# A change to a kernel

A Trainium2 kernel in raw Bass. Each change is traced through the code before it is run; then its result is given, and at the end why.

## The inputs

From the reference program:

~~~python
D_MODEL = 1024
BATCH = 1
SEQ = 256
DEPTH = 1
N_DIFF_HEADS = 4
DIFF_HEAD_DIM = 64
DIFF_V_DIM = 2 * DIFF_HEAD_DIM
DIFF_WIDTH = N_DIFF_HEADS * DIFF_V_DIM
N_MLSTM_HEADS = 4
MLSTM_QK_DIM = 64
MLSTM_V_DIM = 128
MLSTM_WIDTH = N_MLSTM_HEADS * MLSTM_V_DIM
MIX_WIDTH = DIFF_WIDTH + MLSTM_WIDTH
CONV_WIDTH = 4
CHUNK = 64
Q_BLOCK = 128
D_FF = 4 * D_MODEL
ROPE_THETA = 10000.0
EPS = 1e-6
IN_SIZES = (
    N_DIFF_HEADS * 2 * DIFF_HEAD_DIM,
    N_DIFF_HEADS * 2 * DIFF_HEAD_DIM,
    DIFF_WIDTH,
    N_MLSTM_HEADS * MLSTM_QK_DIM,
    N_MLSTM_HEADS * MLSTM_QK_DIM,
    MLSTM_WIDTH,
    MLSTM_WIDTH,
    N_MLSTM_HEADS,
    N_MLSTM_HEADS,
)
IN_WIDTH = sum(IN_SIZES)
IN_OFFSETS = tuple(int(o) for o in np.cumsum(IN_SIZES)[:-1])
CONV_CH = 2 * N_MLSTM_HEADS * MLSTM_QK_DIM
DEPTH_2 = 2
N_HEADS = 16
HEAD_DIM = D_MODEL // N_HEADS
ROPE_DIM = HEAD_DIM // 4
ROPE_THETA_2 = 500000.0
ATTN_SCALE = HEAD_DIM ** -0.5
N_DIL = len(DILATED_PAIRS)
BAND_BLOCK = 128
def setup_inputs(seed=0):
    out = dict(first_inputs(seed))
    for name, value in second_inputs(seed + 1).items():
        if name != "x":
            out[name + "_2"] = value
    return out
def setup_inputs(seed=0):
    import zlib
    import numpy as np
    out = dict(_drawn_inputs(seed))
    spreads = {}
    factors = {'conv_b': 5.146,
     'b_igate': 8.0,
     'lambda_q2': 5.863,
     'lambda_k2': 8.0,
     'a_q_norm_2': 5.524,
     'a_k_norm_2': 6.022,
     'b_q_norm_2': 7.272,
     'b_k_norm_2': 7.165,
     'ffn_conv_b_2': 8.0,
     'lambda_q1': 8.0,
     'lambda_k1': 8.0}
    for name, (base, spread) in spreads.items():
        noise = np.random.default_rng([zlib.crc32(name.encode()), seed]).standard_normal(out[name].shape)
        drawn = base * np.exp(spread * noise) if base else spread * noise
        out[name] = __import__('jax').numpy.asarray(drawn.astype(out[name].dtype))
    for name, factor in factors.items():
        out[name] = (out[name] * factor).astype(out[name].dtype)
    return out
~~~

## The kernel

This version passes the check below. Parts that the changes do not touch are left out, as marked.

~~~python
from contextlib import ExitStack, contextmanager
import numpy as np
import concourse.bass as bass
import concourse.mybir as mybir
F32 = mybir.dt.float32
F32R = mybir.dt.float32r
ALU = mybir.AluOpType
ACT = mybir.ActivationFunctionType
AX = mybir.AxisListType
P = 128
S = 256
TOK = S // P
D = 1024
KT = D // P
HD = 64
SLOTS = 4
QW = 1024
# ... lines 18 to 27 left out
ROT = 16
# ... lines 29 to 39 left out
    src = np.arange(P)
# ... lines 41 to 55 left out
    row, col = np.arange(P)[:, None], np.arange(P)[None, :]
# ... lines 57 to 75 left out
    where, cols, n = {}, [], 0
    for name, a in parts.items():
        flat = np.asarray(a).reshape(P, -1)
        where[name] = (n, flat.shape[1])
# ... lines 80 to 82 left out
class Stage:
    def __init__(self, name, trips=1, uses=(), quarters=(), counts=None):
        self.name, self.trips, self.uses, self.quarters = name, trips, list(uses), list(quarters)
        self.counts = dict(counts or {})
        assert trips == 1 or len(self.quarters) % SLOTS == 0
class Plan:
# ... lines 89 to 112 left out
    def at(self, s, key, k, i=0):
        per = s.per.get(key, 0) if s.trips > 1 else 0
        v = s.base.get(key, 0) + k
        return v if per == 0 else i * per + v
    def filled(self, s, name, i=0):
        bank, n = s.use[name]
        return self.at(s, ("bank", bank), n + 1, i)
    def free(self, s, name, i=0):
        bank, n = s.use[name]
        return self.at(s, ("bank", bank), n, i)
    def slot(self, s, n):
        return (s.q0 + n) % SLOTS
    def turn(self, s, n, i=0, ahead=0):
        v = (s.q0 + n + ahead) // SLOTS
        return v if s.trips == 1 else i * (len(s.quarters) // SLOTS) + v
def up_names(tag):
# ... lines 129 to 135 stand in the diff
    return [None] * 3 + ["r2"] + [None] * 3 + ["r3"]
def row_out_uses():
    return [("r0", 0), ("r2", 2), ("r1", 1), ("r3", 3)]
# ... lines 139 to 143 left out
def make_plan():
# ... lines 145 to 152 left out
        counts={"gates": 5, "lnf": 2, "gate_w": 2, "rot": 4, "cv": 4, "ecv": 1, "mqk": 2, "dve_step": 12, "act_step": 2})
# ... lines 154 to 174 left out
    acc = [(f"acc{b}", b) for b in range(4)]
    def ffn(tag):
        up = {"cv": 4, "silu": 1, "u": 1, "uhi": 1, "ulo": 1, "dve_step": 4}
        return [
            Stage(f"ffn_{tag}_head", uses=up_names("a") + up_names("b"),
                  quarters=[None] * 3 + ["a3"] + [None] * 3 + ["b3"] + [None] * 2,
                  counts={k: 2 * v for k, v in up.items()}),
            Stage(f"ffn_{tag}_loop", trips=(U2 - 3) // 2, uses=up_names("a") + up_names("b"),
                  quarters=[None] * 3 + ["a3"] + [None] * 5 + ["b3"] + [None] * 2,
                  counts={k: 2 * v for k, v in up.items()}),
# ... lines 185 to 187 left out
    mlp_up = {"u": 1, "uhi": 1, "ulo": 1}
    stages = [
        Stage("load", counts={"dve_step": 5}),
# ... lines 191 to 203 stand in the diff
        norm_stage("norm_ffn_a", 4), *ffn("a"),
        norm_stage("norm_b"), half_b,
        turn_stage("turn_b"),
        Stage("out_b", uses=row_out_uses(), quarters=row_out_quarters()),
# ... lines 208 to 212 left out
def blocks_kernel(nc, ins, out, at_const, at_col, at_row):
    plan = make_plan()
    st = plan.stage
    at, filled, free = plan.at, plan.filled, plan.free
    with ExitStack() as ctx:
# ... lines 218 to 221 left out
        ps = ctx.enter_context(nc.psum_tensor("ps", [P, 8, 512], F32))
        w_in = sb("w_stage", [P, SLOTS, QW])
        w_hi = sb("w_hi", [P, SLOTS, QW], F32R)
        w_lo = sb("w_lo", [P, SLOTS, QW], F32R)
        x = sb("x", [P, TOK, D])
        xn = sb("xn", [P, TOK, D])
        o_sb = sb("o_sb", [P, TOK, D])
        aT_hi = sb("aT_hi", [P, KT, S], F32R)
        aT_lo = sb("aT_lo", [P, KT, S], F32R)
        u32 = sb("u32", [P, 4 * S])
        u_hi = sb("u_hi", [P, 4 * S], F32R)
        u_lo = sb("u_lo", [P, 4 * S], F32R)
        hid = sb("hid", [P, 4, S])
# ... lines 235 to 259 left out
        def col(name, j=None, n=1):
            a, w = at_col[name]
            return cols[:, a:a + w] if j is None else cols[:, a + j:a + j + n]
        def row(name):
            a, n = at_row[name]
            return rows[:, a:a + n]
# ... lines 266 to 268 left out
        def stat(name, n=1):
            if name not in cell:
                cell[name] = (sum(m for _, m in cell.values()), n)
            a, m = cell[name]
            return small[:, a:a + m]
# ... lines 274 to 279 left out
        full = [sem(f"full{b}") for b in range(8)]
        drained = [sem(f"drained{b}") for b in range(8)]
        loaded = [sem(f"loaded{q}") for q in range(SLOTS)]
        hi_done = [sem(f"hi_done{q}") for q in range(SLOTS)]
# ... lines 284 to 292 stand in the diff
        def is_drained(stg, name, i=0):
            return drained[stg.use[name][0]], filled(stg, name, i)
        def is_free(stg, name, i=0):
            return drained[stg.use[name][0]], free(stg, name, i)
        def bank(stg, name):
            return stg.use[name][0]
        def was_read(stg, n, i):
            by = stg.released[n]
            if isinstance(by, str):
# ... lines 302 to 310 stand in the diff
                yield 0
            else:
                with eng.Fori(0, stg.trips) as i:
                    yield i
# ... lines 315 to 322 stand in the diff
                self.eng.wait_ge(s[self.key], at(self.stg, self.key, self.n, self.i))
            def leave(self):
                want = self.stg.per.get(self.key, 0)
                assert self.n == want, f"{self.stg.name} {self.key}: {self.n} increments, {want} in the plan"
# ... lines 327 to 439 left out
                u["tiles"] = u["tok"] + 1
# ... lines 441 to 449 left out
        def _(pe):
            def await_weights(stg, n, i):
                slot = plan.slot(stg, n)
                pe.wait_ge(lo_done[slot], plan.turn(stg, n, i) + 1)
                return slot
            def signal(stg, n, ins_):
                by = stg.released[n]
                if not isinstance(by, str):
                    ins_.then_inc(used[by[0][1]], 1)
            def dense_rows(stg, i, n0, names, turned=None, tiles=range(KT)):
                for k in tiles:
                    q, kk = divmod(k, 2)
                    slot = await_weights(stg, n0 + q, i)
                    if turned:
                        pe.wait_ge(*is_drained(st[turned], f"t{k}"))
                    wh, wl = (w[:, slot, kk * 512:(kk + 1) * 512] for w in (w_hi, w_lo))
                    for t in range(TOK):
                        o = ps[:, bank(stg, names[t]), :]
                        if k == 0:
                            pe.wait_ge(*is_free(stg, names[t], i))
                        ah, al = (a[:, k, t * P:(t + 1) * P] for a in (aT_hi, aT_lo))
                        pe.matmul(o, ah, wh, start=(k == 0), stop=False)
                        pe.matmul(o, ah, wl, start=False, stop=False)
                        last = pe.matmul(o, al, wh, start=False, stop=(k == KT - 1))
                        if k == KT - 1:
                            last.then_inc(full[bank(stg, names[t])], 1)
                    if kk == 1 and q < 3:
                        signal(stg, n0 + q, last)
            def dense_cols(stg, i, n0, names, turned=None):
                for q in range(4):
                    slot = await_weights(stg, n0 + q, i)
                    for kk in range(2):
# ... lines 482 to 484 left out
                        for f in range(4):
                            c0 = kk * 512 + f * P
                            wh, wl = (w[:, slot, c0:c0 + P] for w in (w_hi, w_lo))
                            o = ps[:, bank(stg, names[f]), 0:S]
                            if k == 0:
                                pe.wait_ge(*is_free(stg, names[f], i))
                            pe.matmul(o, wh, aT_hi[:, k, :], start=(k == 0), stop=False)
                            pe.matmul(o, wh, aT_lo[:, k, :], start=False, stop=False)
                            last = pe.matmul(o, wl, aT_hi[:, k, :], start=False, stop=(k == KT - 1))
                            if k == KT - 1:
# ... lines 495 to 501 stand in the diff
                        ah, al = (u[:, f * S + t * P:f * S + (t + 1) * P] for u in (u_hi, u_lo))
# ... lines 503 to 523 stand in the diff
                        elif order == "in":
                            m = const("perm_in")
                            o = o.rearrange("p (r t c) -> p r t c", t=TOK, c=8)[:, :, t, :]
                        else:
# ... lines 528 to 537 stand in the diff
                for u in range(n + 2):
                    if u < n:
                        un = units[u]
                        b = bank(stg, f"s{u}")
                        pe.wait_ge(*is_free(stg, f"s{u}", i))
# ... lines 543 to 550 left out
                        for t in range(units[v]["tiles"]):
# ... lines 552 to 604 left out
            for u in range(n + 2):
# ... lines 606 to 635 left out
                    for t in range(units[v]["tiles"]):
# ... lines 637 to 647 left out
                if h >= 1 and not odd and h <= NH1:
# ... lines 649 to 654 left out
                    pe.matmul(ps[:, 6, 256:385], w[:, 2 * P:3 * P], vm(1)[:, g, 0:129],
                              start=False, stop=True).then_inc(full[6], 1)
            pe.wait_ge(s["osq"], at(S_, "osq", 3))
            turn(st["turn_mix"], o_sb, None)
# ... lines 659 to 665 stand in the diff
                pe.wait_ge(s["ulo"], at(stg, "ulo", n, i))
            A4, B4 = [f"a{f}" for f in range(4)], [f"b{f}" for f in range(4)]
            S_ = st["mlp_head"]
            dense_cols(S_, 0, 0, A4, "norm_mlp")
# ... lines 670 to 673 left out
            with trips(pe, S_) as i:
                dense_cols(S_, i, 0, A4)
                await_hidden(S_, 0, i)
# ... lines 677 to 683 stand in the diff
                    dense_rows(S_, i, n, (f"q{g}0", f"q{g}1"), turned if g == 0 else None)
                    dense_rows(S_, i, n + 4, (f"k{g}0", f"k{g}1"))
                    turn_heads(S_, (f"qt{g}0", f"qt{g}1"), i, 4 * g + 2)
                    dense_rows(S_, i, n + 8, (f"v{g}0", f"v{g}1"))
# ... lines 688 to 691 left out
            def ffn(tag):
# ... lines 693 to 699 left out
                with trips(pe, S_) as i:
# ... lines 701 to 705 left out
                    down(S_, i, 10, range(2))
                S_ = st[f"ffn_{tag}_tail"]
                dense_cols(S_, 0, 0, A4)
# ... lines 709 to 715 stand in the diff
                project_heads(S_, i, NG, "norm_a")
                attention(S_, units_a(), i, prob, "prob")
            for b in (4, 5):
                pe.wait_ge(drained[b], at(st["turn_a"], ("bank", b), 0))
# ... lines 720 to 727 left out
            for b in (4, 5):
                pe.wait_ge(drained[b], at(st["turn_b"], ("bank", b), 0))
            turn(st["turn_b"], o_sb, None)
            project_out("out_b", "turn_b")
            ffn("b")
        @block.scalar
        def _(act):
            chain = Chain(act, "act_step")
            LN_EXP = "natural_log_exp_and_others"
            def split(stg, n, i=0):
                if stg.q0 + n + SLOTS >= plan.nq:
                    return
                slot = plan.slot(stg, n)
                act.wait_ge(*was_read(stg, n, i))
                act.wait_ge(loaded[slot], (plan.turn(stg, n, i, SLOTS) + 1) * 16)
                act.activation(w_hi[:, slot, :], w_in[:, slot, :], ACT.Copy).then_inc(hi_done[slot], 1)
            def splits(stg, ns, i=0):
                for n in ns:
                    split(stg, n, i)
# ... lines 747 to 786 stand in the diff
                for u in range(n + 1):
                    if u < n:
                        un = units[u]
                        act.wait_ge(*is_drained(stg, f"s{u}", i))
# ... lines 791 to 793 left out
                        for g, (c, W, _) in enumerate(un["segments"]):
                            last = act.activation(prob[:, u % 2, c:c + W], sm[:, u % 2, c:c + W], ACT.Exp, scale=-1.0,
                                                  bias=stat(f"nmax{u % 2}", 2)[:, g:g + 1],
                                                  accum_out=stat(f"den{u % 2}", 2)[:, g:g + 1])
# ... lines 798 to 803 left out
                        W = units[v]["tiles"] * P
# ... lines 805 to 820 left out
            def evac_k(stg, name, i, j0, scale):
                act.wait_ge(*is_full(stg, name, i))
                b = bank(stg, name)
                act.activation(kT[:, j0:j0 + 2, :], ps[:, b, :].rearrange("p (j s) -> p j s", j=2), ACT.Copy,
                               scale=scale).then_inc(drained[b], 1)
# ... lines 826 to 832 stand in the diff
            act.activation(gt_hi[:], gt_in[:], ACT.Copy).then_inc(s["gate_w"], 1)
            act.wait_ge(s["lam"], 1)
            act.activation(stat("elam", 2), stat("dots", 2), ACT.Exp).then_inc(s["lam"], 1)
# ... lines 836 to 899 left out
                    W = units[v]["tiles"] * P
# ... lines 901 to 918 left out
            act.wait_ge(s["orstd"], at(S_, "orstd", 1))
            for h in range(4):
                last = act.activation(o_sb[:, 1, h * P:(h + 1) * P], o_sb[:, 1, h * P:(h + 1) * P], ACT.Copy,
                                      scale=stat("orstd", 16)[:, 8 + h:9 + h])
# ... lines 923 to 931 stand in the diff
                    act.activation(hid[:, f, :], ps[:, 4 + f, 0:S], ACT.Relu).then_inc(drained[4 + f], 1)
            def hidden_hi(stg, i, n, W=4 * S):
                act.wait_ge(s["u"], at(stg, "u", n, i))
                act.activation(u_hi[:, 0:W], u32[:, 0:W], ACT.Copy).then_inc(s["uhi"], 1)
# ... lines 936 to 945 left out
            with trips(act, S_) as i:
                splits(S_, range(0, 4), i)
# ... lines 948 to 955 stand in the diff
                    for t in range(TOK):
                        act.wait_ge(*is_full(S_, names[t], i))
                        if n[0] >= 2:
                            act.wait_ge(s["ms8"], at(S_, "ms8", n[0] - 1, i))
                        act.activation(sqb[:, t, :], ps[:, bank(S_, names[t]), :], ACT.Square,
                                       scale=HD ** -0.5).then_inc(s["sq"], 1)
# ... lines 962 to 977 left out
            def ffn(tag, layer):
# ... lines 979 to 1011 left out
                convolve(S_, 0, A4, U2 - 1, 1)
# ... lines 1013 to 1021 stand in the diff
                project_heads(S_, i, NG, 0)
# ... lines 1023 to 1032 stand in the diff
                project_heads(S_, i, 1, 1)
# ... lines 1034 to 1041 stand in the diff
            pool.memset(qz[:], 0.0).then_inc(s["const_ready"], 1)
            for t in range(TOK):
# ... lines 1044 to 1053 left out
        def _(dve):
            chain = Chain(dve, "dve_step")
            link = chain.link
            def split(stg, n, i=0):
                if stg.q0 + n + SLOTS >= plan.nq:
                    return
                slot = plan.slot(stg, n)
                dve.wait_ge(hi_done[slot], plan.turn(stg, n, i, SLOTS) + 1)
                dve.tensor_tensor(w_lo[:, slot, :], w_in[:, slot, :], w_hi[:, slot, :].bitcast(F32),
                                  ALU.subtract).then_inc(lo_done[slot], 1)
# ... lines 1064 to 1070 stand in the diff
                    b = bank(stg, f"t{k}")
# ... lines 1072 to 1119 stand in the diff
                for u in range(n + 2):
                    if u < n:
                        un = units[u]
                        dve.wait_ge(*is_full(stg, f"s{u}", i))
# ... lines 1124 to 1139 left out
                    if u >= 2:
# ... lines 1141 to 1144 left out
                        for g, c, oc in un["outs"]:
                            if stg.trips > 1:
                                dst = o_sb[:, un["tok"], bass.ds(i * 512 + oc, HD)]
# ... lines 1148 to 1150 left out
            def sum_square(un, v, counted):
# ... lines 1152 to 1156 left out
                dve.tensor_tensor_reduce(out=rt[:, v % 2, :], in0=o, in1=o, scale=1.0 / VD, scalar=0.0, op0=ALU.mult,
                                         op1=ALU.add, accum_out=stat("oms", 16)[:, j:j + 1]).then_inc(s["oms"], 1)
            rtmp = xq[:, 0, 0:S]
# ... lines 1160 to 1166 stand in the diff
            dve.tensor_tensor(gt_lo[:], gt_in[:], gt_hi[:].bitcast(F32), ALU.subtract).then_inc(s["gate_w"], 1)
            dve.wait_ge(s["const_in"], 32)
            lam = row("lambda").rearrange("p (v d) -> p v d", v=4)
            for j in range(2):
                last = dve.tensor_tensor_reduce(out=rt[:, j, 0:HD], in0=lam[:, 2 * j, :], in1=lam[:, 2 * j + 1, :],
                                                scale=1.0, scalar=0.0, op0=ALU.mult, op1=ALU.add,
                                                accum_out=stat("dots", 2)[:, j:j + 1])
# ... lines 1174 to 1233 left out
            for f in range(4):
                dve.wait_ge(s["cv"], at(S_, "cv", f + 1))
                for back in (1, 2, 3):
                    ins_ = dve.scalar_tensor_tensor(out=hid[:, f, back:S], in0=ps[:, 4 + f, 0:S - back],
# ... lines 1238 to 1330 left out
            for t, h0 in ((0, 0), (1, 4)):
                ov = o_sb[:, t, h0 * P:].rearrange("p (h c) -> p h c", c=P)
                r = stat("orstd", 16)[:, t * 8 + h0:t * 8 + 8]
# ... lines 1334 to 1342 stand in the diff
                if stg is not st["mlp_head"] or n > 1:
                    dve.wait_ge(s["uhi"], at(stg, "uhi", n - 1, i))
                    dve.wait_ge(s["ulo"], at(stg, "ulo", n - 1, i))
                dve.tensor_tensor(u32[:], hid[:].rearrange("p a b -> p (a b)"), hid[:].rearrange("p a b -> p (a b)"),
# ... lines 1347 to 1361 left out
            with trips(dve, S_) as i:
                splits(S_, range(0, 4), i)
# ... lines 1364 to 1371 stand in the diff
                    for t in range(TOK):
                        dve.wait_ge(s["sq"], at(S_, "sq", n[0] + 1, i))
                        dve.tensor_reduce(stat(f"ms8{t}", 8), sqb[:, t, :].rearrange("p (h d) -> p h d", d=HD),
                                          AX.X, ALU.add).then_inc(s["ms8"], 1)
# ... lines 1376 to 1384 left out
                        r1, r2 = (rt[:, c, :].rearrange("p (h d) -> p h d", d=ROT) for c in range(2))
# ... lines 1386 to 1402 left out
            def ffn(tag):
                W = 2 * S
                cw = col(f"cw2{tag}").rearrange("p (j c) -> p j c", c=16)
                def convolve(stg, i, names, j, n):
                    for f in range(4):
                        dve.wait_ge(s["cv"], at(stg, "cv", 4 * (n - 1) + f + 1, i))
                        for back in (1, 2):
                            sc = cw[:, bass.ds(j, 1), 4 * f + 2 - back:4 * f + 3 - back].rearrange("p a b -> p (a b)")
                            ins_ = dve.scalar_tensor_tensor(out=hid[:, f, back:S], in0=ps[:, 4 + f, 0:S - back],
# ... lines 1412 to 1445 left out
                chain.enter(S_, 0)
                splits(S_, range(0, 4))
# ... lines 1448 to 1457 stand in the diff
                project_heads(S_, i, NG, 0)
# ... lines 1459 to 1469 stand in the diff
                project_heads(S_, i, 1, 1)
# ... lines 1471 to 1480 stand in the diff
    def twice(a):
        return np.concatenate([a, a], 0)
# ... lines 1483 to 1534 left out
~~~

## The check

Each version is built for the chip and then run in the instruction-level simulator with its race detector on. The run must end, and the outputs must be finite and agree with the reference within bounds. A version can fail by a data race, a semaphore race, a deadlock, NaN or inf, wrong values, a read of memory that it has not written, or a refusal by the build. The simulator fills memory that was never written with NaN and refuses most reads of bytes that still belong to an earlier tile. The race detector takes semaphore waits and drains, with what follows from them, as order. Queue order serves between TensorE's matmuls and transposes, except in the row-tile case below; on another engine it does not order a compute instruction's write after an earlier compute instruction's read, whatever the distance. It also counts as data races, when nothing orders them, two engines on one PSUM bank and 32-partition quadrant, reads included; two matmuls from different row tiles of one tiling mode into one bank and quadrant; and two Pool instructions in which different Q7 cores both read or both write the same 16 partitions, the cores being counted from each operand's start partition. A wait on an engine's compute instruction covers its earlier compute instructions. Most reads of SBUF or PSUM bytes last written under another tensor's name are refused, padding included.

## Change 1, to the kernel above

~~~diff
--- before.py
+++ after.py
@@ -129,7 +129,7 @@
     return [(f"{tag}{f}", 4 + f) for f in range(4)]
 def norm_stage(name, first_bank=0, **more):
     return Stage(name, uses=[(f"t{k}", (first_bank + k) % 8) for k in range(8)],
-                 counts={"hiT": 8, "ms": 2, "rstd": 1, "xn": 2, "act_step": 1, **more})
+                 counts={"hiT": 8, "mh": 4, "ms": 2, "rstd": 2, "xn": 4, "act_step": 2, **more})
 def turn_stage(name, **more):
     return Stage(name, uses=[(f"t{k}", k) for k in range(8)], counts={"hiT": 8, **more})
 def row_out_quarters():
@@ -191,13 +191,13 @@
         norm_stage("norm_in1"), in1, mix,
         turn_stage("turn_mix"),
         Stage("out1", uses=row_out_uses(), quarters=row_out_quarters()),
-        Stage("post_mix", counts={"msq": 4, "pms": 1, "rstd": 1, "act_step": 1, "x_new": 2}),
+        Stage("post_mix", counts={"msq": 4, "pms": 2, "prstd": 2, "act_step": 2, "x_new": 4}),
         norm_stage("norm_mlp", 4),
         Stage("mlp_head", uses=up_names("a") + up_names("b"),
               quarters=[None] * 3 + ["a3"] + [None] * 3 + ["b3"] + [None] * 4, counts={k: 2 * v for k, v in mlp_up.items()}),
         Stage("mlp_loop", trips=U1 - 2, uses=up_names("a"), quarters=[None] * 3 + ["a3"] + [None] * 4, counts=mlp_up),
         Stage("mlp_tail", uses=acc, quarters=[None] * 3 + ["acc3"]),
-        Stage("post_mlp", counts={"msq": 4, "pms": 1, "rstd": 1, "act_step": 1, "x_new": 2}),
+        Stage("post_mlp", counts={"msq": 4, "pms": 2, "prstd": 2, "act_step": 2, "x_new": 4}),
         norm_stage("norm_a"), half_a,
         turn_stage("turn_a"),
         Stage("out_a", uses=row_out_uses(), quarters=row_out_quarters()),
@@ -284,9 +284,9 @@
         lo_done = [sem(f"lo_done{q}") for q in range(SLOTS)]
         used = [sem(f"used{q}") for q in range(SLOTS)]
         s = {n: sem(n) for n in (
-            "x_in0", "x_in1", "ident_in", "cols_in", "const_in", "gate_in", "stored", "hiT", "ms", "rstd", "xn", "act_step", "dve_step",
+            "x_in0", "x_in1", "ident_in", "cols_in", "const_in", "gate_in", "stored", "hiT", "mh", "ms", "rstd", "xn", "act_step", "dve_step",
             "gates", "lnf", "rot", "cv", "ecv", "mqk", "sig", "gated", "prob", "pd", "oms", "wm",
-            "orstd", "osq", "sq", "ms8", "rs8", "silu", "u", "uhi", "ulo", "msq", "pms", "x_new",
+            "orstd", "osq", "sq", "ms8", "rs8", "silu", "u", "uhi", "ulo", "msq", "pms", "prstd", "x_new",
             "lam", "const_ready", "gate_w", "unit")}
         def is_full(stg, name, i=0):
             return full[stg.use[name][0]], filled(stg, name, i)
@@ -302,9 +302,12 @@
                 return is_full(stg, by, i)
             return used[by[0][1]], at(stg, by[0], by[1], i)
         def after_post(name):
-            return [(s["x_new"], at(st[name], "x_new", t + 1)) for t in range(TOK)]
-        def after_sum(name, last):
-            return [is_drained(st[name], last[t]) for t in range(TOK)]
+            return [[(s["x_new"], at(st[name], "x_new", 2 * t + h + 1)) for h in range(2)] for t in range(TOK)]
+        def after_sum(name, rows_):
+            return [[is_drained(st[name], f"{rows_}{2 * t + h}") for h in range(2)] for t in range(TOK)]
+        OUT_SPLITS = ((4,), (5,), (), (), (6, 7))
+        MLP_SPLITS = ((), (), (0,), (1,), (2, 3))
+        FFN_SPLITS = ((), (), (), (), (6, 7))
         @contextmanager
         def trips(eng, stg):
             if stg.trips == 1:
@@ -315,8 +318,8 @@
         class Chain:
             def __init__(self, eng, key):
                 self.eng, self.key, self.n = eng, key, 0
-            def enter(self, stg, i):
-                self.stg, self.i, self.n = stg, i, 0
+            def enter(self, stg, i, done=0):
+                self.stg, self.i, self.n = stg, i, done
             def link(self, ins):
                 self.n += 1
                 ins.then_inc(s[self.key], 1)
@@ -495,7 +498,41 @@
                                 last.then_inc(full[bank(stg, names[f])], 1)
                     if q < 3:
                         signal(stg, n0 + q, last)
-            def down(stg, i, n0, tiles, first=False, final=False):
+            def last_rows(stg, n0, names):
+                for t in range(TOK):
+                    b = bank(stg, names[t])
+                    o = ps[:, b, :]
+                    for k in range(KT):
+                        q, kk = divmod(k, 2)
+                        slot = await_weights(stg, n0 + q, 0)
+                        if k == 0:
+                            pe.wait_ge(*is_free(stg, names[t]))
+                        wh, wl = (w[:, slot, kk * 512:(kk + 1) * 512] for w in (w_hi, w_lo))
+                        ah, al = (a[:, k, t * P:(t + 1) * P] for a in (aT_hi, aT_lo))
+                        pe.matmul(o, ah, wh, start=(k == 0), stop=False)
+                        pe.matmul(o, ah, wl, start=False, stop=False)
+                        last = pe.matmul(o, al, wh, start=False, stop=(k == KT - 1))
+                        if k == KT - 1:
+                            last.then_inc(full[b], 1)
+                        elif t == TOK - 1 and kk == 1:
+                            signal(stg, n0 + q, last)
+            def last_down(stg, n0, tiles):
+                for t in range(TOK):
+                    for h in range(2):
+                        for f in tiles:
+                            slot = await_weights(stg, n0 + f, 0)
+                            ah, al = (u[:, f * S + t * P:f * S + (t + 1) * P] for u in (u_hi, u_lo))
+                            wh, wl = (w[:, slot, h * 512:(h + 1) * 512] for w in (w_hi, w_lo))
+                            o = ps[:, 2 * t + h, :]
+                            end = f == tiles[-1]
+                            pe.matmul(o, ah, wh, start=False, stop=False)
+                            pe.matmul(o, ah, wl, start=False, stop=False)
+                            last = pe.matmul(o, al, wh, start=False, stop=end)
+                            if end:
+                                last.then_inc(full[2 * t + h], 1)
+                            elif t == TOK - 1 and h == 1:
+                                signal(stg, n0 + f, last)
+            def down(stg, i, n0, tiles, first=False):
                 for f in tiles:
                     slot = await_weights(stg, n0 + f, i)
                     for t in range(TOK):
@@ -503,21 +540,18 @@
                         for h in range(2):
                             wh, wl = (w[:, slot, h * 512:(h + 1) * 512] for w in (w_hi, w_lo))
                             o = ps[:, 2 * t + h, :]
-                            b0 = first and f == tiles[0]
-                            e0 = final and f == tiles[-1]
-                            pe.matmul(o, ah, wh, start=b0, stop=False)
+                            pe.matmul(o, ah, wh, start=(first and f == tiles[0]), stop=False)
                             pe.matmul(o, ah, wl, start=False, stop=False)
-                            last = pe.matmul(o, al, wh, start=False, stop=e0)
-                            if e0:
-                                last.then_inc(full[2 * t + h], 1)
-                    if not e0:
-                        signal(stg, n0 + f, last)
-            def turn(stg, src, order):
-                for k in range(KT):
-                    if stg is not st["norm_in1"]:
-                        pe.wait_ge(*is_free(stg, f"t{k}"))
-                    b = bank(stg, f"t{k}")
-                    for t in range(TOK):
+                            last = pe.matmul(o, al, wh, start=False, stop=False)
+                    signal(stg, n0 + f, last)
+            def turn(stg, src, order, ready=None):
+                for t in range(TOK):
+                    if ready:
+                        pe.wait_ge(*ready[t])
+                    for k in range(KT):
+                        if t == 0 and stg is not st["norm_in1"]:
+                            pe.wait_ge(*is_free(stg, f"t{k}"))
+                        b = bank(stg, f"t{k}")
                         o = ps[:, b, 0:S]
                         if order is None:
                             m, o = ident, o[:, t * P:(t + 1) * P]
@@ -528,10 +562,10 @@
                             m = const("perm_out")
                             o = o.rearrange("p (r t c) -> p r t c", t=TOK, c=2)[:, :, t, :]
                         last = pe.transpose(o, src[:, t, k * P:(k + 1) * P], m)
-                    last.then_inc(full[b], 1)
+                        if t == TOK - 1:
+                            last.then_inc(full[b], 1)
             def norm(stg, order=None):
-                pe.wait_ge(s["xn"], at(stg, "xn", 2))
-                turn(stg, xn, order)
+                turn(stg, xn, order, [(s["xn"], at(stg, "xn", 2 * t + 2)) for t in range(TOK)])
             def attention(stg, units, i, probs, ready=None, prefix=""):
                 units = list(units)
                 n = len(units)
@@ -659,7 +693,7 @@
             def project_out(name, turned):
                 stg = st[name]
                 dense_rows(stg, 0, 0, ("r0", "r2"), turned)
-                dense_rows(stg, 0, 4, ("r1", "r3"))
+                last_rows(stg, 4, ("r1", "r3"))
             project_out("out1", "turn_mix")
             norm(st["norm_mlp"])
             def await_hidden(stg, n, i):
@@ -677,7 +711,7 @@
                 down(S_, i, 4, range(4))
             S_ = st["mlp_tail"]
             await_hidden(S_, 0, 0)
-            down(S_, 0, 0, range(4), final=True)
+            last_down(S_, 0, range(4))
             def project_heads(S_, i, groups, turned):
                 for g in range(groups):
                     n = g * 12
@@ -709,7 +743,7 @@
                 await_hidden(S_, 0, 0)
                 down(S_, 0, 4, range(2))
                 await_hidden(S_, 1, 0)
-                down(S_, 0, 6, range(2), final=True)
+                last_down(S_, 6, range(2))
             norm(st["norm_a"], "in")
             S_ = st["half_a"]
             with trips(pe, S_) as i:
@@ -747,40 +781,51 @@
             def rsqrt(dst, src, tmp, key):
                 chain.link(act.activation(tmp, src, ACT.Ln, bias=EPS))
                 act.activation(dst, tmp, ACT.Exp, scale=-0.5).then_inc(s[key], 1)
-            def turned(stg, gain):
+            def turned(stg, gain, out_stage=None, halfway=()):
                 for k in range(KT):
                     act.wait_ge(*is_full(stg, f"t{k}"))
                     g = 1.0 if gain is None else gain[:, k:k + 1]
                     act.activation(aT_hi[:, k, :], ps[:, bank(stg, f"t{k}"), 0:S], ACT.Copy, scale=g).then_inc(s["hiT"], 1)
-            def norm(stg, gain, x_ready):
-                chain.enter(stg, 0)
-                act.wait_ge(*x_ready[0])
-                act.activation(hid[:].rearrange("p a b -> p (a b)"), x[:, 0, :], ACT.Square, scale=D ** -0.5,
-                               accum_out=stat("ms", 2)[:, 0:1]).then_inc(s["ms"], 1)
-                act.wait_ge(s["ms"], at(stg, "ms", 2))
-                rsqrt(stat("rstd", 2), stat("ms", 2), stat("lnms", 2), "rstd")
-                act.wait_ge(*x_ready[1])
-                act.wait_ge(s["rstd"], at(stg, "rstd", 1))
-                act.activation(xn[:, 1, :], x[:, 1, :], ACT.Copy, scale=stat("rstd", 2)[:, 1:2]).then_inc(s["xn"], 1)
-                chain.leave()
-                if stg is st["norm_in1"]:
-                    first_split(0)
-                turned(stg, gain)
+                    if k == KT // 2 - 1:
+                        splits(out_stage, halfway)
+            def norm_squares(stg, x_ready, t):
+                for h in range(2):
+                    act.wait_ge(*x_ready[t][h])
+                    act.activation(u32[:, h * 512:(h + 1) * 512], x[:, t, h * 512:(h + 1) * 512], ACT.Square,
+                                   scale=D ** -0.5, accum_out=stat("mh", 4)[:, 2 * t + h:2 * t + h + 1])\
+                        .then_inc(s["mh"], 1)
+            def norm_scale(stg, t):
+                act.wait_ge(s["ms"], at(stg, "ms", t + 1))
+                rsqrt(stat("rstd", 2)[:, t:t + 1], stat("ms", 2)[:, t:t + 1], stat("lnms", 2)[:, t:t + 1], "rstd")
+                act.wait_ge(s["rstd"], at(stg, "rstd", t + 1))
+                act.activation(xn[:, t, 512:], x[:, t, 512:], ACT.Copy, scale=stat("rstd", 2)[:, t:t + 1])\
+                    .then_inc(s["xn"], 1)
+            def post_tile(stg, out_stage, rows_, t):
+                for h in range(2):
+                    n = 2 * t + h
+                    act.wait_ge(*is_full(out_stage, f"{rows_}{n}"))
+                    act.activation(hid[:].rearrange("p a b -> p (a b)")[:, h * 512:(h + 1) * 512],
+                                   ps[:, n, :], ACT.Square, scale=D ** -0.5,
+                                   accum_out=stat("msq", 4)[:, n:n + 1]).then_inc(s["msq"], 1)
+                act.wait_ge(s["pms"], at(stg, "pms", t + 1))
+                rsqrt(stat("prstd", 2)[:, t:t + 1], stat("pms", 2)[:, t:t + 1], stat("lnms", 2)[:, t:t + 1], "prstd")
+            def sum_and_norm(out_stage, rows_, stg, gain, where, post=None):
+                x_ready = after_post(post.name) if post else after_sum(out_stage.name, rows_)
+                for t in range(TOK):
+                    if post:
+                        chain.enter(post, 0, t)
+                        post_tile(post, out_stage, rows_, t)
+                    norm_squares(stg, x_ready, t)
+                    splits(out_stage, where[2 * t])
+                    chain.enter(stg, 0, t)
+                    norm_scale(stg, t)
+                    if t == 0:
+                        splits(out_stage, where[1])
+                turned(stg, gain, out_stage, where[3])
+                splits(out_stage, where[4])
             def first_split(slot):
                 act.wait_ge(loaded[slot], 16)
                 act.activation(w_hi[:, slot, :], w_in[:, slot, :], ACT.Copy).then_inc(hi_done[slot], 1)
-            def post_norm(name, out_stage, names):
-                stg = st[name]
-                chain.enter(stg, 0)
-                for n, nm in enumerate(names):
-                    act.wait_ge(*is_full(out_stage, nm))
-                    act.activation(hid[:].rearrange("p a b -> p (a b)")[:, (n % 2) * 512:(n % 2 + 1) * 512],
-                                   ps[:, n, :], ACT.Square, scale=D ** -0.5,
-                                   accum_out=stat("msq", 4)[:, n:n + 1]).then_inc(s["msq"], 1)
-                    act.wait_ge(s["msq"], at(stg, "msq", n + 1))
-                act.wait_ge(s["pms"], at(stg, "pms", 1))
-                rsqrt(stat("prstd", 2), stat("pms", 2), stat("lnms", 2), "rstd")
-                chain.leave()
             def attention(stg, units, i):
                 units = list(units)
                 n = len(units)
@@ -826,7 +871,12 @@
             act.preload_act_table_set(LN_EXP)
             S_ = st["norm_in1"]
             act.wait_ge(s["cols_in"], 16)
-            norm(S_, col("g_mix"), [(s[f"x_in{t}"], 16) for t in range(TOK)])
+            for t in range(TOK):
+                norm_squares(S_, [[(s[f"x_in{t}"], 16)] * 2 for t in range(TOK)], t)
+                chain.enter(S_, 0, t)
+                norm_scale(S_, t)
+            first_split(0)
+            turned(S_, col("g_mix"))
             for slot in range(1, SLOTS):
                 first_split(slot)
             act.wait_ge(s["gate_in"], 16)
@@ -923,9 +973,8 @@
             last.then_inc(s["osq"], 1)
             chain.leave()
             turned(st["turn_mix"], col("g_heads"))
-            splits(st["out1"], range(8))
-            post_norm("post_mix", st["out1"], ("r0", "r1", "r2", "r3"))
-            norm(st["norm_mlp"], col("g_mlp"), after_post("post_mix"))
+            splits(st["out1"], range(4))
+            sum_and_norm(st["out1"], "r", st["norm_mlp"], col("g_mlp"), OUT_SPLITS, st["post_mix"])
             def relu_rows(stg, i, names, first):
                 for f in range(4):
                     act.wait_ge(*is_full(stg, names[f], i))
@@ -948,8 +997,6 @@
                 relu_rows(S_, i, A4, False)
                 splits(S_, range(4, 8), i)
                 hidden_hi(S_, i, 1)
-            splits(st["mlp_tail"], range(4))
-            post_norm("post_mlp", st["mlp_tail"], [f"acc{b}" for b in range(4)])
             def project_heads(S_, i, groups, layer):
                 n = [0]
                 def head_norms(names):
@@ -1013,9 +1060,8 @@
                 splits(S_, range(4, 6))
                 act.wait_ge(*was_read(S_, 5, 0))
                 hidden_hi(S_, 0, 1, W)
-                splits(S_, range(6, 8))
                 act.preload_act_table_set(LN_EXP)
-            norm(st["norm_a"], col("g_a"), after_post("post_mlp"))
+            sum_and_norm(st["mlp_tail"], "acc", st["norm_a"], col("g_a"), MLP_SPLITS, st["post_mlp"])
             S_ = st["half_a"]
             with trips(act, S_) as i:
                 chain.enter(S_, i)
@@ -1023,10 +1069,10 @@
                 attention(S_, units_a(), i)
                 chain.leave()
             turned(st["turn_a"], None)
-            splits(st["out_a"], range(8))
-            norm(st["norm_ffn_a"], col("g_fa"), after_sum("out_a", ("r1", "r3")))
+            splits(st["out_a"], range(4))
+            sum_and_norm(st["out_a"], "r", st["norm_ffn_a"], col("g_fa"), OUT_SPLITS)
             ffn("a", 0)
-            norm(st["norm_b"], col("g_b"), after_sum("ffn_a_tail", ("acc1", "acc3")))
+            sum_and_norm(st["ffn_a_tail"], "acc", st["norm_b"], col("g_b"), FFN_SPLITS)
             S_ = st["half_b"]
             with trips(act, S_) as i:
                 chain.enter(S_, i)
@@ -1034,8 +1080,8 @@
                 attention(S_, units_b(), i)
                 chain.leave()
             turned(st["turn_b"], None)
-            splits(st["out_b"], range(8))
-            norm(st["norm_ffn_b"], col("g_fb"), after_sum("out_b", ("r1", "r3")))
+            splits(st["out_b"], range(4))
+            sum_and_norm(st["out_b"], "r", st["norm_ffn_b"], col("g_fb"), OUT_SPLITS)
             ffn("b", 1)
         @block.gpsimd
         def _(pool):
@@ -1064,7 +1110,7 @@
             def splits(stg, ns, i=0):
                 for n in ns:
                     split(stg, n, i)
-            def turned(stg, gain):
+            def turned(stg, gain, out_stage=None, halfway=()):
                 for k in range(KT):
                     dve.wait_ge(s["hiT"], at(stg, "hiT", k + 1))
                     g = 1.0 if gain is None else gain[:, k:k + 1]
@@ -1072,48 +1118,58 @@
                     dve.scalar_tensor_tensor(out=aT_lo[:, k, :], in0=ps[:, b, 0:S], scalar=g,
                                              in1=aT_hi[:, k, :].bitcast(F32), op0=ALU.mult,
                                              op1=ALU.subtract).then_inc(drained[b], 1)
-            def norm(stg, gain, x_ready):
-                dve.wait_ge(*x_ready[1])
-                dve.tensor_tensor_reduce(out=u32[:], in0=x[:, 1, :], in1=x[:, 1, :], scale=1.0 / D, scalar=0.0,
-                                         op0=ALU.mult, op1=ALU.add,
-                                         accum_out=stat("ms", 2)[:, 1:2]).then_inc(s["ms"], 1)
-                dve.wait_ge(*x_ready[0])
-                dve.wait_ge(s["rstd"], at(stg, "rstd", 1))
-                dve.tensor_scalar(xn[:, 0, :], x[:, 0, :], stat("rstd", 2)[:, 0:1], None, ALU.mult).then_inc(s["xn"], 1)
-                if stg is st["norm_in1"]:
-                    first_split(0)
-                turned(stg, gain)
+                    if k == KT // 2 - 1:
+                        splits(out_stage, halfway)
+            def norm_mean(stg, t):
+                dve.wait_ge(s["mh"], at(stg, "mh", 2 * t + 2))
+                m = stat("mh", 4)
+                dve.tensor_tensor(stat("ms", 2)[:, t:t + 1], m[:, 2 * t:2 * t + 1], m[:, 2 * t + 1:2 * t + 2],
+                                  ALU.add).then_inc(s["ms"], 1)
+            def norm_scale(stg, x_ready, t):
+                dve.wait_ge(*x_ready[t][0])
+                dve.wait_ge(s["rstd"], at(stg, "rstd", t + 1))
+                dve.tensor_scalar(xn[:, t, 0:512], x[:, t, 0:512], stat("rstd", 2)[:, t:t + 1], None, ALU.mult)\
+                    .then_inc(s["xn"], 1)
+            def post_tile(stg, out_stage, rows_, gain, t):
+                m = stat("msq", 4)
+                for h in range(2):
+                    b = 2 * t + h
+                    sl = slice(h * 512, (h + 1) * 512)
+                    dve.wait_ge(s["msq"], at(stg, "msq", b + 1))
+                    if h == 1:
+                        dve.tensor_tensor(stat("pms", 2)[:, t:t + 1], m[:, 2 * t:2 * t + 1], m[:, 2 * t + 1:2 * t + 2],
+                                          ALU.add).then_inc(s["pms"], 1)
+                    dve.tensor_tensor(xn[:, t, sl], ps[:, b, :], gain[:, sl], ALU.mult).then_inc(drained[b], 1)
+                dve.wait_ge(s["prstd"], at(stg, "prstd", t + 1))
+                for h in range(2):
+                    sl = slice(h * 512, (h + 1) * 512)
+                    dve.wait_ge(*is_drained(out_stage, f"{rows_}{2 * t + h}"))
+                    dve.scalar_tensor_tensor(out=x[:, t, sl], in0=xn[:, t, sl], scalar=stat("prstd", 2)[:, t:t + 1],
+                                             in1=x[:, t, sl], op0=ALU.mult, op1=ALU.add).then_inc(s["x_new"], 1)
+            def sum_tile(out_stage, rows_, t):
+                for h in range(2):
+                    b = 2 * t + h
+                    sl = slice(h * 512, (h + 1) * 512)
+                    dve.wait_ge(*is_full(out_stage, f"{rows_}{b}"))
+                    dve.tensor_tensor(x[:, t, sl], ps[:, b, :], x[:, t, sl], ALU.add).then_inc(drained[b], 1)
+            def sum_and_norm(out_stage, rows_, stg, gain, where, post=None, post_gain=None):
+                x_ready = after_post(post.name) if post else after_sum(out_stage.name, rows_)
+                for t in range(TOK):
+                    if post:
+                        post_tile(post, out_stage, rows_, post_gain, t)
+                    else:
+                        sum_tile(out_stage, rows_, t)
+                    splits(out_stage, where[2 * t])
+                    norm_mean(stg, t)
+                    norm_scale(stg, x_ready, t)
+                    if t == 0:
+                        splits(out_stage, where[1])
+                turned(stg, gain, out_stage, where[3])
+                splits(out_stage, where[4])
             def first_split(slot):
                 dve.wait_ge(hi_done[slot], 1)
                 dve.tensor_tensor(w_lo[:, slot, :], w_in[:, slot, :], w_hi[:, slot, :].bitcast(F32),
                                   ALU.subtract).then_inc(lo_done[slot], 1)
-            def post_norm(name, gain):
-                stg = st[name]
-                dve.wait_ge(s["msq"], at(stg, "msq", 4))
-                m = stat("msq", 4).rearrange("p (t h) -> p t h", h=2)
-                dve.tensor_tensor(stat("pms", 2).rearrange("p (t h) -> p t h", h=1), m[:, :, 0:1], m[:, :, 1:2],
-                                  ALU.add).then_inc(s["pms"], 1)
-                dve.wait_ge(s["rstd"], at(stg, "rstd", 1))
-                for b in range(4):
-                    t, h = divmod(b, 2)
-                    sl = slice(h * 512, (h + 1) * 512)
-                    dve.scalar_tensor_tensor(out=xn[:, t, sl], in0=ps[:, b, :], scalar=stat("prstd", 2)[:, t:t + 1],
-                                             in1=row(gain)[:, sl], op0=ALU.mult, op1=ALU.mult).then_inc(drained[b], 1)
-                for t in range(TOK):
-                    for h in range(2):
-                        b = 2 * t + h
-                        sl = slice(h * 512, (h + 1) * 512)
-                        if h == 0:
-                            dve.wait_ge(drained[b + 1], at(stg, ("bank", b + 1), 0))
-                            last = dve.tensor_tensor(x[:, t, sl], x[:, t, sl], xn[:, t, sl], ALU.add)
-                        else:
-                            dve.tensor_tensor(x[:, t, sl], x[:, t, sl], xn[:, t, sl], ALU.add).then_inc(s["x_new"], 1)
-            def add_rows(stg, names):
-                for b in range(4):
-                    t, h = divmod(b, 2)
-                    dve.wait_ge(*is_full(stg, names[b]))
-                    sl = slice(h * 512, (h + 1) * 512)
-                    dve.tensor_tensor(x[:, t, sl], ps[:, b, :], x[:, t, sl], ALU.add).then_inc(drained[b], 1)
             def attention(stg, units, i, lag_out=2):
                 units = list(units)
                 n = len(units)
@@ -1160,7 +1216,11 @@
             S_ = st["load"]
             chain.enter(S_, 0)
             dve.wait_ge(s["cols_in"], 16)
-            norm(st["norm_in1"], col("g_mix"), [(s[f"x_in{t}"], 16) for t in range(TOK)])
+            for t in range(TOK):
+                norm_mean(st["norm_in1"], t)
+                norm_scale(st["norm_in1"], [[(s[f"x_in{t}"], 16)] * 2 for t in range(TOK)], t)
+            first_split(0)
+            turned(st["norm_in1"], col("g_mix"))
             for slot in range(1, SLOTS):
                 first_split(slot)
             dve.wait_ge(s["gate_w"], 1)
@@ -1334,9 +1394,8 @@
                 dve.tensor_tensor(ov, ov, r.unsqueeze(2).broadcast_to([P, 8 - h0, P]), ALU.mult).then_inc(s["osq"], 1)
             chain.leave()
             turned(st["turn_mix"], col("g_heads"))
-            splits(st["out1"], range(8))
-            post_norm("post_mix", "mix_post")
-            norm(st["norm_mlp"], col("g_mlp"), after_post("post_mix"))
+            splits(st["out1"], range(4))
+            sum_and_norm(st["out1"], "r", st["norm_mlp"], col("g_mlp"), OUT_SPLITS, st["post_mix"], row("mix_post"))
             def square(stg, i, n, before):
                 for f in range(4):
                     dve.wait_ge(*is_drained(stg, before[f], i))
@@ -1364,8 +1423,6 @@
                 square(S_, i, 1, A4)
                 splits(S_, range(4, 8), i)
                 hidden_lo(S_, i, 1)
-            splits(st["mlp_tail"], range(4))
-            post_norm("post_mlp", "mlp_post")
             def project_heads(S_, i, groups, layer):
                 n = [0]
                 def head_norms(names, which, j):
@@ -1448,10 +1505,9 @@
                 convolve(S_, 0, A4, U2 - 1, 1)
                 splits(S_, range(4, 6))
                 hidden_lo(S_, 0, 1, W)
-                splits(S_, range(6, 8))
                 chain.leave()
-                add_rows(S_, [f"acc{b}" for b in range(4)])
-            norm(st["norm_a"], col("g_a"), after_post("post_mlp"))
+            sum_and_norm(st["mlp_tail"], "acc", st["norm_a"], col("g_a"), MLP_SPLITS, st["post_mlp"],
+                         row("mlp_post"))
             S_ = st["half_a"]
             with trips(dve, S_) as i:
                 chain.enter(S_, i)
@@ -1459,11 +1515,10 @@
                 attention(S_, units_a(), i)
                 chain.leave()
             turned(st["turn_a"], None)
-            splits(st["out_a"], range(8))
-            add_rows(st["out_a"], ("r0", "r1", "r2", "r3"))
-            norm(st["norm_ffn_a"], col("g_fa"), after_sum("out_a", ("r1", "r3")))
+            splits(st["out_a"], range(4))
+            sum_and_norm(st["out_a"], "r", st["norm_ffn_a"], col("g_fa"), OUT_SPLITS)
             ffn("a")
-            norm(st["norm_b"], col("g_b"), after_sum("ffn_a_tail", ("acc1", "acc3")))
+            sum_and_norm(st["ffn_a_tail"], "acc", st["norm_b"], col("g_b"), FFN_SPLITS)
             S_ = st["half_b"]
             with trips(dve, S_) as i:
                 chain.enter(S_, i)
@@ -1471,10 +1526,11 @@
                 attention(S_, units_b(), i)
                 chain.leave()
             turned(st["turn_b"], None)
-            splits(st["out_b"], range(8))
-            add_rows(st["out_b"], ("r0", "r1", "r2", "r3"))
-            norm(st["norm_ffn_b"], col("g_fb"), after_sum("out_b", ("r1", "r3")))
+            splits(st["out_b"], range(4))
+            sum_and_norm(st["out_b"], "r", st["norm_ffn_b"], col("g_fb"), OUT_SPLITS)
             ffn("b")
+            for t in range(TOK):
+                sum_tile(st["ffn_b_tail"], "acc", t)
 def lay_out(inputs):
     def feat(a):
         return np.asarray(a, np.float32).reshape(-1, P).T
~~~

### Trace

1. Inventory, in diff order.
 - Counts: `norm_stage` gets `mh` 4, `rstd` 2, `xn` 4, `act_step` 2. `post_mix` and `post_mlp` get `pms` 2, `prstd` 2, `act_step` 2, `x_new` 4.
 - New semaphores `mh` and `prstd`; `after_post` and `after_sum` return a pair per tile; three split tables are added.
 - `Chain.enter` takes `done`.
 - PE: `last_rows` (banks 1, 3), `last_down` (banks 0 to 3), `down` without `final`, `turn` with t outermost, `norm` waiting per tile.
 - ACT: `norm_squares` (writes `u32`, `mh`), `norm_scale`, `post_tile` (writes `hid`, `msq`, `prstd`), `sum_and_norm`, halfway splits.
 - DVE: `norm_mean`, `norm_scale`, `post_tile`, `sum_tile`, `sum_and_norm`.
 - Call sites: split ranges shrink to 4 or vanish, `leave` calls of norm and post go, a final `sum_tile` loop follows `ffn("b")`.

2. `norm_in1`, by hand. ACT t=0 waits `x_in0`, squares both halves into `u32[0:512]` and `u32[512:1024]`, `mh` reaches 2. DVE waits `mh` >= 2, adds into `ms[:, 0:1]`, `ms` = 1. ACT waits `ms` >= 1, links Ln, then Exp gives `rstd` = 1. ACT scales columns 512 and up, DVE scales 0:512, so `xn` = 2. At t=1 ACT rewrites `u32`. Is that write ordered after the t=0 one? ACT's `ms` >= 1 wait follows DVE's wait on `mh` >= 2, which closes it.

3. Chain values there. `chain.enter(S_, 0, t)` sets n to t, and `link` makes it t+1. With stage base B0 the waits are B0+1 and B0+2, and the increments on `act_step` are the first and second of this stage. These agree, as no other stage links between the two tiles.

4. `turn`, t outermost. t=0 transposes go to columns of banks t0 to t7, then t=1 fills the others and increments `full[b]` once. Could the second transpose destroy the first? The Trainium skill's PSUM page says clearing touches bits and not data, and transposes here do not accumulate on one another, so the first half stays. Readers wait for `full`, which comes at t=1. Closed. For `norm_mlp`, bank 4 comes first and bank 0 at k=4; `is_free` at t=0 protects each.

5. `out1`, weights. Quarters 0 to 3 are consumed by `dense_rows`, 4 to 7 by `last_rows`. `splits(st["out1"], range(4))` produces quarters 4 to 7 in w_hi/w_lo, since `split` works SLOTS ahead. Is a needed split stuck behind a wait on `last_rows`' output? No: all four come before `sum_and_norm`. Quarter 4 is signalled at t=1, k=1, quarter 5 at k=3, quarter 6 at k=5; quarter 7 is released by `r3`. The splits of 4 and 5 sit after t=0 on ACT and wait on PE progress that does not need them, and on the weight load. Closed.

6. `post_tile`, t=0, banks 0 and 1. ACT waits full r0, squares into `hid[0:512]`, then r1 into the other half. DVE waits `msq` base+1, multiplies bank 0 by gain into `xn`, then waits base+2, writes `pms`, multiplies bank 1. ACT and DVE on one bank are ordered by `msq`; PE works on another bank, 1 or 3, meanwhile. ACT then waits `pms` base+1. Does tile 1 overwrite `hid` unordered? That `pms` wait covers both earlier squares through `msq`, so no.

7. ACT's steps in `sum_and_norm(st["out1"], "r", st["norm_mlp"], ...)`, with `act_step` equal to B on entering `post_mix`.
 - `chain.enter(post, 0, t)` with t=0 sets stage `post_mix`, n = 0.
 - `rsqrt(... "prstd")` runs `chain.link(act.activation(tmp, src, ACT.Ln, bias=EPS))`. `link` does `self.n += 1`, `ins.then_inc(s[self.key], 1)`, then `self.eng.wait_ge(s[self.key], at(self.stg, self.key, self.n, self.i))`. Value B+1, wait B+1: met.
 - Exp gives `prstd` +1. DVE waits for it and writes both halves of `x[:, 0]`, `x_new` +2.
 - `norm_squares` for norm_mlp t=0 waits `x_new` base+1 and base+2, both met; `mh` +2. Its `u32` write has no pending reader at this point.
 - `splits(out_stage, where[0])` handles quarter 4 and waits only for PE, the weight load and so on.
 - `chain.enter(stg, 0, t)` switches to `norm_mlp`, n = 0.
 - `norm_scale` waits `ms` base+1, met by DVE's `norm_mean`, then links Ln: n = 1.

8. Which number does that last wait carry? `at` returns `s.base.get(key, 0) + k` for a stage of one trip. Stages stand in the order `post_mix`, `norm_mlp`. `post_mix` now declares `"act_step": 2`, so the base of `norm_mlp` is B+2 and the wait is for B+3. The actual increments so far are two: the Ln of post tile 0 and the Ln of norm tile 0, giving B+2. The other `post_mix` link belongs to t=1, which ACT issues later in the same loop.

9. Can anything else supply the missing increment? `act_step` is the key of ACT's own `Chain(act, "act_step")`, and DVE's uses `"dve_step"`. The increment that would satisfy the wait is the post tile 1 Ln, behind it in ACT's own stream. The body of Plan that forms the bases is left out, but `at` uses one base per stage and key. The prior sequence, post at base+1 followed by norm at its own base+1 with counts of 1 each, needs bases that accumulate declared counts. If both stages shared a base, the old norm wait would name the post's own number and be met before its Ln had finished. The new semaphore `prstd` separates the Exp signals of the interleaved stages; `act_step` received no such separation.

10. Do the other interleaved keys show the same fault? `msq`, `pms`, `prstd` and `x_new` belong to post stages only; `mh`, `ms`, `rstd`, `xn` to norm stages only. Each then counts monotonically with its waits. Only `act_step` is declared by both and alternates post, norm, post, norm.

11. What hangs. ACT stops before the Exp of `rstd`. DVE, in `norm_scale` of norm_mlp t=0, waits `rstd` base+1 for ever. PE may finish `last_rows`, then waits in `norm` for `xn` base+2. No engine can progress past that.

12. Remaining places, briefly. `norm_ffn_a`, `norm_b` and `norm_ffn_b` have no post stage, so their chain values would be right. `norm_a` with `post_mlp` repeats the fault. `last_down` waits for its weights and marks stop on the last f; its signals at t=1, h=1 cover the earlier reads of each quarter. The allocated width of `small` for four new `mh` columns is in left-out lines, so nothing rests on it. `leave` is no longer called in the new norm and post code.

13. Weighing. Steps 2 to 6 show the earlier new accesses ordered, and no data race precedes the stop. The fault of steps 7 to 9 holds on every schedule, because a single in-order ACT stream waits for its own later increment: B+3 wanted, B+2 present. The forecast is a deadlock at the first tile of `norm_mlp`, whether found at build or in the simulator.

Verdict before the run: it deadlocks (chance of passing: 3 in 100).

### Result

The version deadlocked.

~~~text
DeadlockException: Deadlock detected!
simulate(): machine quiescent with 12 timeline(s) still parked — deadlock:
  Core 0: ACT waits for an instruction of its own.
  The program has branches, so an instruction said to be still to come may never run.
  Core 0: ACT is stuck at I-5774 (Activation, kernel.py:783): act_step (Sem144) is 9 and must be >= 10. ACT I-5785 (Activation, kernel.py:782) would add 1, but comes 6 instructions after this wait, on the same engine; 27 more instructions would add to it.
  Core 0: PL is stuck at I-10004 (EventSemaphore, just after kernel.py:1098): barrier_Pool_Activation_PE_DVE_SP_gather (Sem96) is 0 and must be >= 4. SP I-10001 (Drain, just after kernel.py:409) would add 1, but comes 270 instructions after I-130, where SP is stuck; 3 more instructions would add to it.
  Core 0: PE is stuck at I-1702 (EventSemaphore, just 
~~~

## Trying a fix

Steps 8 and 9 found this: ACT I-5774, the Exp at line 783, sees `act_step` at 9, B+2, and needs 10, B+3; I-5785 at line 782 is tile 1's post Ln. Waits must follow issue order, B+1 to B+4, for `norm_a` too.

~~~diff
--- before.py
+++ after.py
@@ -814,9 +814,9 @@
                 for t in range(TOK):
                     if post:
-                        chain.enter(post, 0, t)
+                        chain.enter(post, 0, 2 * t)
                         post_tile(post, out_stage, rows_, t)
                     norm_squares(stg, x_ready, t)
                     splits(out_stage, where[2 * t])
-                    chain.enter(stg, 0, t)
+                    chain.enter(stg, 0, 2 * t - 1 if post else t)
                     norm_scale(stg, t)
                     if t == 0:
~~~

With post base B and norm base B+2, the links wait for B+1, B+2, B+3 and B+4, exactly in issue order. Declared totals stay at four, and norms without a post keep their values. The arithmetic needs each post stage before its norm with no `act_step` counts declared between them, as printed. The remaining risk is a second fault hidden by the early stop, such as a race in the later norms or the left-out width of `small`; the printed orderings look closed, so passing is likely. Chance of passing: 82 in 100.

The patched version passed the check.

The pass confirms that four `act_step` waits in issue order cure the hang and reveal no second fault; the version was not run on a chip. "Waits must follow issue order, B+1 to B+4" is too strong as the only remedy: with a separate key for each kind of stage, each key's own count would follow its issue order. Every overlap of the change stays. The cost is that `2 * t - 1` assumes a norm base two above its post's. The call for `post_mlp` and `norm_a` runs through the same two lines.

## Why change 1 failed

A wait is satisfiable only if increments that do not stand behind it reach its number. `at` adds one base per stage and key; the lines of Plan that accumulate the bases in stage order are left out, but the message's 9 present and 10 wanted are what accumulated bases give; with a shared base this wait would have been met. Before the change ACT finished the post stage before the norm, so issue order and stage order agreed. A chip would hang too: the ACT queue is strict FIFO, and the Trainium skill's page on debugging hangs lists unsatisfiable waits as a cause. Not run there.

The trace in hindsight. The forecast was right. Steps 8 and 9 decided it, and they hold. Step 9 inferred accumulating bases without seeing those Plan lines, and the message's numbers agree. Step 5 places the splits of quarters 4 and 5 after t=0, but that of quarter 4 stands inside tile 0, between `norm_squares` and `norm_scale`, as step 7 has it; the forecast does not rest on this. Step 7's claim that the `u32` write "has no pending reader" rests on left-out mix lines; the patched version keeps that write and passed. Step 12's repeat in `post_mlp` and `norm_a` was never reached in the failing run; the patched version's shared lines remove it.

To carry over. When a change interleaves two stages that were run one after the other, check each semaphore key that both stages declare: with one base per stage, a wait in the later stage counts all increments of the earlier one, including those the engine has yet to issue.
